# A change to a kernel

A Trainium2 kernel in Tile. Each change is traced through the code before it is run; then its result is given, and at the end why.

## The inputs

From the reference program:

~~~python
D_MODEL = 1024
BATCH = 1
SEQ = 256
DEPTH = 2
N_MIXERS = 2
N_ATTN_LAYERS = (DEPTH + 1) // 2
N_SSM_LAYERS = DEPTH // 2
D_FF = 2816
ATTN_HEADS = 16
ATTN_HEAD_DIM = 64
KV_RANK = 256
IDX_HEADS = 8
IDX_HEAD_DIM = 64
TOPK_MAX = 256
Q_BLOCK = 128
ATTN_Q_DIM = ATTN_HEADS * ATTN_HEAD_DIM
ATTN_IN = ATTN_Q_DIM + KV_RANK + IDX_HEADS * IDX_HEAD_DIM + IDX_HEAD_DIM + IDX_HEADS
SSM_INNER = 2 * D_MODEL
SSM_HEAD_DIM = 64
SSM_HEADS = SSM_INNER // SSM_HEAD_DIM
SSM_GROUPS = 4
SSM_STATE = 128
SSM_CONV = 4
SSM_CHUNK = 128
SSM_CONV_DIM = SSM_INNER + 2 * SSM_GROUPS * SSM_STATE
SSM_IN = SSM_INNER + SSM_CONV_DIM + SSM_HEADS
DEEPNORM_ALPHA = (2.0 * DEPTH) ** 0.25
DEEPNORM_BETA = (8.0 * DEPTH) ** -0.25
LN_EPS = 1e-5
RMS_EPS = 1e-6
kernel_name = 'hybrid_dsa_ssd_macaron_deepnorm'
~~~

The reference program's inputs, by name, type and shape:

~~~text
x: float32 [1, 256, 1024]
ln_g: float32 [2, 3, 1024]
ln_b: float32 [2, 3, 1024]
ffn1_w_in: float32 [2, 1024, 5632]
ffn1_w_out: float32 [2, 2816, 1024]
ffn2_w_in: float32 [2, 1024, 5632]
ffn2_w_out: float32 [2, 2816, 1024]
attn_w_in: float32 [1, 1024, 1864]
attn_kv_norm: float32 [1, 256]
attn_w_uk: float32 [1, 16, 64, 256]
attn_w_uv: float32 [1, 16, 256, 64]
attn_w_out: float32 [1, 1024, 1024]
ssm_w_in: float32 [1, 1024, 5152]
ssm_conv_w: float32 [1, 4, 3072]
ssm_conv_b: float32 [1, 3072]
ssm_dt_bias: float32 [1, 32]
ssm_a_log: float32 [1, 32]
ssm_d: float32 [1, 32]
ssm_norm_g: float32 [1, 2048]
ssm_w_out: float32 [1, 2048, 1024]
~~~

## The kernel

This version passes the check below. Parts that the changes do not touch are left out, as marked.

~~~python
from contextlib import ExitStack
import numpy as np
import concourse.bass as bass
import concourse.tile as tile
from concourse import mybir
from concourse._compat import with_exitstack
from concourse.masks import make_identity
F32 = mybir.dt.float32
F32R = mybir.dt.float32r
AF = mybir.ActivationFunctionType
ALU = mybir.AluOpType
AX = mybir.AxisListType
D = 1024
SEQ = 256
DEPTH = 2
DK = D // 128
FF = 2816
NJ = FF // 128
HEADS = 16
HD = 64
KVR = 256
IH = 8
TOPK = 64
INNER = 2048
SH = 32
SG = 4
ALPHA = (2.0 * DEPTH) ** 0.25
LN_EPS = 1e-5
RMS_EPS = 1e-6
MASKED = -1e30
TAKEN = -3e38
OQ, OC, OQI, OKI, OWI = 0, 1024, 1280, 1792, 1856
OZ, OXS, OB, OCC, ODT = 0, 2048, 4096, 4608, 5120
NA_ATTN = KVR + IH + HD
def chunk_units(cols, per):
    return [(k, min(per, DK - k), cols) for k in range(0, DK, per)]
def ffn_units(ws, wi, wo, wide, lag):
    def colblk(c0):
        return wi[:, c0:c0 + 128]
    def ktile(blk):
        n = blk.shape[1]
        return blk.reshape(DK, 128, n).transpose(1, 0, 2)
    def out_unit(j):
        ws.append(wo[j * 128:(j + 1) * 128])
# ... lines 45 to 55 left out
    for j in range(NJ - lag, NJ):
        out_unit(j)
def a_units(ws, blk, per):
    t = blk.reshape(DK, 128, -1).transpose(1, 0, 2)
    for k in range(0, DK, per):
        n = min(per, DK - k)
        ws.append(t[:, k:k + n].reshape(128, -1))
def b_units(ws, wi, c0, n):
    for c in range(c0, c0 + n * 128, 128):
        ws.append(wi[:, c:c + 128].reshape(DK, 128, 128).transpose(1, 0, 2).reshape(128, -1))
def attn_units(ws, wi, uk, uv, wo):
    blk = np.concatenate([wi[:, OC:OC + KVR], wi[:, OWI:OWI + IH], wi[:, OKI:OKI + HD]], axis=1)
    a_units(ws, blk, 3)
    a_units(ws, wi[:, OQ:OQ + 512], 2)
    b_units(ws, wi, OQI, 4)
    b_units(ws, wi, OQ + 512, 4)
    ukt = uk.transpose(2, 0, 1).reshape(KVR, HEADS * HD)
    uvt = uv.transpose(1, 0, 2).reshape(KVR, HEADS * HD)
    for w in (ukt, uvt):
        for r in range(2):
            ws.append(w[r * 128:(r + 1) * 128])
    for k in range(8):
        ws.append(wo[k * 128:(k + 1) * 128])
def ssd_units(ws, wi, wo):
    def zcol(g):
        return wi[:, OZ + g * 512:OZ + (g + 1) * 512]
    def out(g):
        for k in range(4 * g, 4 * g + 4):
            ws.append(wo[k * 128:(k + 1) * 128])
    blk = np.concatenate([wi[:, ODT:ODT + SH], zcol(0)], axis=1)
    a_units(ws, blk[:, :272], 3)
    a_units(ws, blk[:, 272:], 3)
    a_units(ws, zcol(1), 2)
    b_units(ws, wi, OB, 8)
    b_units(ws, wi, OXS, 4)
    for g in range(2):
        a_units(ws, zcol(g + 2), 2)
        b_units(ws, wi, OXS + (g + 1) * 512, 4)
    out(0)
    b_units(ws, wi, OXS + 3 * 512, 4)
    for g in range(1, SG):
        out(g)
WIDE = 2
LAG = 6
def all_units(v):
    ws = []
    ffn_units(ws, v['ffn1_w_in'][0], v['ffn1_w_out'][0], WIDE, LAG)
    attn_units(ws, v['attn_w_in'][0], v['attn_w_uk'][0], v['attn_w_uv'][0], v['attn_w_out'][0])
    ffn_units(ws, v['ffn2_w_in'][0], v['ffn2_w_out'][0], WIDE, LAG)
    ffn_units(ws, v['ffn1_w_in'][1], v['ffn1_w_out'][1], WIDE, LAG)
    ssd_units(ws, v['ssm_w_in'][0], v['ssm_w_out'][0])
    ffn_units(ws, v['ffn2_w_in'][1], v['ffn2_w_out'][1], WIDE, LAG)
    return ws
class Weights:
    def __init__(self, nc, raw_tile, split_pool, src, widths, slots, raws):
        self.nc, self.raw_tile, self.sp, self.src = nc, raw_tile, split_pool, src
        self.widths, self.slots, self.raws = widths, slots, raws
        self.offs = np.concatenate([[0], np.cumsum(np.array(widths) * 128)]).tolist()
        self.n = len(widths)
        self.loaded = self.made = self.done = 0
        self.raw, self.hl = {}, {}
    def load(self):
        u = self.loaded
        w = self.widths[u]
        t = self.raw_tile("raw")
        self.nc.sync.dma_start(t[:, :w], bass.AP(tensor=self.src.tensor, offset=self.offs[u],
                                                 ap=[[w, 128], [1, w]]))
        self.raw[u] = t
        self.loaded += 1
    def make(self, pool=False):
        nc, u = self.nc, self.made
        while self.loaded <= u:
            self.load()
        w = self.widths[u]
        raw = self.raw.pop(u)
        h = self.sp.tile([128, 1024], F32R, name=f"wh{u}", tag="wh", bufs=self.slots)
        lo = self.sp.tile([128, 1024], F32R, name=f"wl{u}", tag="wl", bufs=self.slots)
        nc.scalar.copy(h[:, :w], raw[:, :w])
        (nc.gpsimd if pool else nc.vector).tensor_sub(lo[:, :w], raw[:, :w], h[:, :w].bitcast(F32))
        self.hl[u] = (h, lo)
        self.made += 1
        self.prefetch()
    def prefetch(self):
        while self.loaded < self.n and self.loaded < self.made + self.raws:
            self.load()
    def pump(self, n=1, pool=False):
        while n and self.made < self.n and self.made < self.done + self.slots:
            self.make(pool)
            n -= 1
    def get(self, u):
        while self.made <= u:
            assert self.made < self.done + self.slots, (u, self.done)
            self.make()
        return self.hl[u]
    def retire(self, upto):
        while self.done < upto:
            self.hl.pop(self.done, None)
            self.done += 1
def head_banks(n, per):
    return [[b + p + 2 * i for i in range(per)] for b in range(0, n, 2 * per) for p in range(2)]
def bcast_rows(ap, off, n):
    return bass.AP(tensor=ap.tensor, offset=ap.offset + off, ap=[[0, 128], [1, n]])
@with_exitstack
def trunk_kernel(ctx: ExitStack, tc: tile.TileContext, widths, x, ln_g, ln_b, wts, kvg, convp,
                 dt_bias, a_log, d_skip, norm_g, out):
    nc = tc.nc
    SLOTS, RAWS = 10, 4
    consts = ctx.enter_context(tc.tile_pool(name="consts", bufs=1))
    ring = ctx.enter_context(tc.tile_pool(name="ring", bufs=1))
    wk = ctx.enter_context(tc.tile_pool(name="wk", bufs=1))
    dram = ctx.enter_context(tc.tile_pool(name="dram", bufs=1, space=bass.MemoryType.DRAM))
    psum = ctx.enter_context(tc.tile_pool(name="psum", bufs=1, space=bass.MemoryType.PSUM))
    ctx.enter_context(tc.manual_schedule())
    cnt = [0]
    def nm(s):
        cnt[0] += 1
        return f"{s}_{cnt[0]}"
    def f4(s):
        return wk.tile([128, 1024], F32, name=nm(s), tag="f4", bufs=12)
    def f2(s):
        return wk.tile([128, 512], F32, name=nm(s), tag="f2", bufs=9)
    def f1(s):
        return wk.tile([128, 256], F32, name=nm(s), tag="f1", bufs=6)
    def r2(s):
        return wk.tile([128, 512], F32R, name=nm(s), tag="r2", bufs=10)
    def tiny(s, n=32):
        return wk.tile([128, n], F32, name=nm(s), tag=f"tiny{n}", bufs=14 if n == 32 else 4)
    def consts_w(s):
        return wk.tile([128, 64], F32, name=nm(s), tag="sp" + s, bufs=1)
    def pmm():
        return psum.tile([128, 512], F32, name=nm("pmm"), tag="pmm", bufs=2)
    def ptr():
        return psum.tile([128, 512], F32, name=nm("ptr"), tag="ptr", bufs=2)
    W = Weights(nc, f4, ring, wts, widths, SLOTS, RAWS)
    xs_ = []
    for t in range(2):
        xt = consts.tile([128, D], F32, name=f"x{t}")
        nc.sync.dma_start(xt, x[0, t * 128:(t + 1) * 128, :])
        xs_.append(xt)
    for _ in range(RAWS):
        W.load()
    ident = consts.tile([128, 128], F32, name="ident")
    make_identity(nc, ident)
    tri = consts.tile([128, 128], F32, name="tri")
    nc.gpsimd.memset(tri, 1.0)
    nc.gpsimd.affine_select(tri, tri, pattern=[[1, 128]], compare_op=ALU.is_ge, fill=0.0,
                            base=0, channel_multiplier=-1)
    after = consts.tile([128, 128], F32, name="after")
    nc.gpsimd.memset(after, 1.0)
    nc.gpsimd.affine_select(after, after, pattern=[[-1, 128]], compare_op=ALU.is_gt, fill=0.0,
                            base=0, channel_multiplier=1)
    cbias = consts.tile([128, 128], F32, name="cbias")
    nc.gpsimd.memset(cbias, 0.0)
    nc.gpsimd.affine_select(cbias, cbias, pattern=[[-1, 128]], compare_op=ALU.is_ge, fill=MASKED,
                            base=0, channel_multiplier=1)
    mhalf = consts.tile([128, 1], F32, name="mhalf")
    nc.gpsimd.memset(mhalf, -0.5)
    kvg_sb = consts.tile([128, 2], F32, name="kvg_sb")
    nc.gpsimd.dma_start(kvg_sb, kvg)
    convp_sb = consts.tile([128, 5, 24], F32, name="convp_sb")
    nc.gpsimd.dma_start(convp_sb, convp)
    dtb = consts.tile([128, SH], F32, name="dtb")
    nc.gpsimd.dma_start(dtb, bcast_rows(dt_bias, 0, SH))
    al = consts.tile([128, SH], F32, name="al")
    nc.gpsimd.dma_start(al, bcast_rows(a_log, 0, SH))
    dsk = consts.tile([128, SH], F32, name="dsk")
    nc.gpsimd.dma_start(dsk, bcast_rows(d_skip, 0, SH))
    def rsqrt_pool(src, eps):
        n = src.shape[1]
        e = tiny("rse")
        nc.gpsimd.tensor_scalar(e[:, :n], src, float(eps), None, op0=ALU.add)
        o = tiny("rs")
        nc.gpsimd.tensor_tensor(o[:, :n], e[:, :n], mhalf.to_broadcast([128, n]) if n > 1 else mhalf, op=ALU.pow)
        return o[:, :n]
    def split_psum(H, L, ps):
        nc.scalar.copy(H, ps)
        nc.vector.tensor_sub(L, ps, H.bitcast(F32))
    def mm3(ps, lh, ll, rh, rl, first, last):
        nc.tensor.matmul(ps, lh, rh, start=first, stop=False)
        nc.tensor.matmul(ps, lh, rl, start=False, stop=False)
        nc.tensor.matmul(ps, ll, rh, start=False, stop=last)
    class XT:
        def __init__(self):
            self.H = wk.tile([128, DK, SEQ], F32R, name=nm("xTH"), tag="xTH", bufs=1)
            self.L = wk.tile([128, DK, SEQ], F32R, name=nm("xTL"), tag="xTL", bufs=1)
        def fill(self, t):
            for hf in range(2):
                ps = ptr()
                for i in range(4):
                    k = 4 * hf + i
                    nc.tensor.transpose(ps[:, i * 128:(i + 1) * 128], xs_[t][:, k * 128:(k + 1) * 128], ident)
                sl = (slice(None), slice(4 * hf, 4 * hf + 4), slice(t * 128, (t + 1) * 128))
                split_psum(self.H[sl], self.L[sl], ps.rearrange("p (k t) -> p k t", k=4))
    def load_ln(i):
        g, b = f4("lng"), f4("lnb")
        nc.gpsimd.dma_start(g, bcast_rows(ln_g, i * D, D))
        nc.gpsimd.dma_start(b, bcast_rows(ln_b, i * D, D))
        return g, b
    def layernorm(t, acc, c, gb):
        g, b = gb
        st = tiny("st", 16)
        for hf in range(2):
            sl = slice(hf * 512, (hf + 1) * 512)
            nc.vector.scalar_tensor_tensor(xs_[t][:, sl], acc[hf], c / ALPHA, xs_[t][:, sl],
                                           op0=ALU.mult, op1=ALU.add)
            nc.vector.bn_stats(st[:, hf * 6:hf * 6 + 6], xs_[t][:, sl])
        mv = tiny("mv", 16)
        nc.vector.bn_aggr(mv[:, :2], st[:, :12].rearrange("p (a b) -> p a b", a=2))
        rstd = rsqrt_pool(mv[:, 1:2], LN_EPS / ALPHA ** 2)
        for hf in range(2):
            sl = slice(hf * 512, (hf + 1) * 512)
            nc.vector.scalar_tensor_tensor(xs_[t][:, sl], xs_[t][:, sl], mv[:, 0:1], g[:, sl],
                                           op0=ALU.subtract, op1=ALU.mult)
            nc.vector.scalar_tensor_tensor(xs_[t][:, sl], xs_[t][:, sl], rstd, b[:, sl],
                                           op0=ALU.mult, op1=ALU.add)
    def accs(only=None):
        return {t: [psum.tile([128, 512], F32, name=nm("acc"), tag=f"acc{t}{h}", bufs=1) for h in range(2)]
                for t in range(2) if only in (None, t)}
    def proj_a(ps, xT, t, u0, n, per, retire, k0=0, k1=DK):
        for k in range(k0, k1):
            H, L = W.get(u0 + k // per)
            c = (k % per) * n
            sl = slice(t * 128, (t + 1) * 128)
            mm3(ps, xT.H[:, k, sl], xT.L[:, k, sl], H[:, c:c + n], L[:, c:c + n], k == 0, k == DK - 1)
            if retire and (k % per == per - 1 or k == DK - 1):
                W.retire(u0 + k // per + 1)
    def proj_b(ps, xT, u):
        H, L = W.get(u)
        for k in range(DK):
            c = slice(k * 128, (k + 1) * 128)
            mm3(ps, H[:, c], L[:, c], xT.H[:, k, :], xT.L[:, k, :], k == 0, k == DK - 1)
        W.retire(u + 1)
    def out_k(acc, t, lh, ll, u, first, last):
        H, L = W.get(u)
        for hf in range(2):
            c = slice(hf * 512, (hf + 1) * 512)
            mm3(acc[t][hf], lh, ll, H[:, c], L[:, c], first, last)
    def tail(acc, c, gb, ks, u, lhs, first, last):
        n = len(ks)
        nxt = None
        for t in range(2):
            for hf in range(2):
                for i, k in enumerate(ks):
                    H, L = W.get(u + i)
                    cs = slice(hf * 512, (hf + 1) * 512)
                    mm3(acc[t][hf], *lhs(k, t), H[:, cs], L[:, cs], first and i == 0, i == n - 1)
                    if t and hf:
                        W.retire(u + i + 1)
                        if i < n - 2:
                            W.pump(1, i % 2 == 1)
            if t and not last:
                nxt = XT()
                nxt.fill(0)
            layernorm(t, acc[t], c, gb)
            if not t:
                W.pump(8)
        return nxt
    def ffn(xT, u0, ln_i, last=False):
        W.raws = 7
        u = u0
        hH, hL = {}, {}
        for w in range(WIDE):
            hH[w], hL[w] = r2("hH"), r2("hL")
        def wide_post(t, w, ps):
            sil = f1("sil")
            nc.scalar.activation(sil, ps[:, :256], AF.Silu)
            h = f1("h")
            nc.vector.tensor_mul(h, ps[:, 256:], sil)
            return h
        def wide_tr(t, w, h):
            pt = ptr()
            for i in range(2):
                nc.tensor.transpose(pt[:, i * 128:(i + 1) * 128], h[:, i * 128:(i + 1) * 128], ident)
            v = pt[:, :256].rearrange("p (j t) -> p j t", j=2)
            sl = (slice(None), slice(None), slice(t * 128, (t + 1) * 128))
            split_psum(hH[w].rearrange("p (j t) -> p j t", j=2)[sl],
                       hL[w].rearrange("p (j t) -> p j t", j=2)[sl], v)
        pend = None
        for t in range(2):
            for w in range(WIDE):
                ps = pmm()
                proj_a(ps, xT, t, u + 4 * w, 512, 2, t == 1, 0, 5)
                if t == 0 and w == WIDE - 1:
                    xT.fill(1)
                proj_a(ps, xT, t, u + 4 * w, 512, 2, t == 1, 5)
                h = wide_post(t, w, ps)
                if pend:
                    wide_tr(*pend)
                pend = (t, w, h)
                if t:
                    W.pump(4)
        u += 4 * WIDE
        acc = accs()
        def lhs(j, t):
            s = slice((j % 2) * 256 + t * 128, (j % 2) * 256 + (t + 1) * 128)
            return hH[j // 2][:, s], hL[j // 2][:, s]
        for j in range(2 * WIDE, NJ):
            ps = pmm()
            proj_b(ps[:, :256], xT, u)
            if pend:
                wide_tr(*pend)
                pend = None
            W.pump(2)
            proj_b(ps[:, 256:], xT, u + 1)
            u += 2
            sil = f1("sil")
            nc.scalar.activation(sil, ps[:, :256], AF.Silu)
            h = f1("h")
            nc.vector.tensor_mul(h, ps[:, 256:], sil)
            if j % 2 == 0:
                hH[j // 2], hL[j // 2] = r2("hH"), r2("hL")
            s = slice((j % 2) * 256, (j % 2 + 1) * 256)
            nc.scalar.copy(hH[j // 2][:, s], h)
            nc.vector.tensor_sub(hL[j // 2][:, s], h, hH[j // 2][:, s].bitcast(F32))
            W.pump(2)
            if j >= LAG:
                jj = j - LAG
# ... lines 373 to 377 left out
        gb = load_ln(ln_i)
        return u + LAG, tail(acc, 0.5, gb, list(range(NJ - LAG, NJ)), u, lhs, False, last)
    def attention(xT, u, ln_i):
        qT = [f4("qT") for _ in range(2)]
        kiT = f1("kiT")
        cT = [r2("cT") for _ in range(2)]
        wsc = [tiny("wsc") for _ in range(2)]
        qv = [q.rearrange("p (k t) -> p k t", k=4) for q in qT]
# ... lines 386 to 400 left out
        def q_wide(t):
            ps = pmm()
            proj_a(ps, xT, t, uq, 512, 2, t == 1)
            qs[t] = f2("qs")
            nc.scalar.copy(qs[t], ps)
# ... lines 406 to 420 left out
        def q_tr(t):
            pt = ptr()
            for i in range(4):
                nc.tensor.transpose(pt[:, i * 128:(i + 1) * 128], qs[t][:, i * 128:(i + 1) * 128], ident)
            nc.scalar.copy(qv[0][:, :, t * 128:(t + 1) * 128], pt.rearrange("p (k t) -> p k t", k=4))
        def b_tile(dst, uu):
            ps = pmm()
            proj_b(ps[:, :256], xT, uu)
            nc.scalar.copy(dst, ps[:, :256])
            W.pump(1)
# ... lines 431 to 435 left out
        W.raws = 4
# ... lines 437 to 451 left out
        def scores(t):
            nk = 128 * (t + 1)
            sc = f1("sc")
            per = 512 // nk
            for hs in head_banks(IH, per):
                ps = ptr()
                for i, h in enumerate(hs):
                    p0 = (h % 2) * 64
                    nc.tensor.matmul(ps[:, i * nk:(i + 1) * nk],
                                     qiT[p0:p0 + 64, (h // 2) * 256 + t * 128:(h // 2) * 256 + (t + 1) * 128],
                                     kiT[p0:p0 + 64, :nk], start=True, stop=True)
                r = f2("ridx")
                nc.scalar.activation(r, ps, AF.Relu, scale=HD ** -0.5)
                for i, h in enumerate(hs):
                    if h == 0:
                        if t:
                            nc.vector.tensor_scalar(sc[:, :128], r[:, :128], wsc[t][:, 0:1], None, op0=ALU.mult)
                        nc.vector.scalar_tensor_tensor(sc[:, nk - 128:nk], r[:, nk - 128:nk], wsc[t][:, 0:1], cbias,
                                                       op0=ALU.mult, op1=ALU.add)
                    else:
                        nc.vector.scalar_tensor_tensor(sc[:, :nk], r[:, i * nk:(i + 1) * nk], wsc[t][:, h:h + 1],
                                                       sc[:, :nk], op0=ALU.mult, op1=ALU.add)
            score.append(sc)
        def topk(t, r0, r1):
            nk = 128 * (t + 1)
            sc = score[t]
            for r in range(r0, r1):
                m8 = tiny("m8")
                nc.vector.max(out=m8[:, :8], in_=sc[:, :nk])
                nc.vector.match_replace(out=sc[:, :nk], in_to_replace=m8[:, :8], in_values=sc[:, :nk],
                                        imm_value=TAKEN)
            if r1 == TOPK // 8:
                m = f1("mb")
                nc.vector.tensor_scalar(m[:, :nk], sc[:, :nk], -2e38, -MASKED, op0=ALU.is_gt, op1=ALU.mult)
                nc.vector.tensor_sub(m[:, nk - 128:nk], m[:, nk - 128:nk], cbias)
                mb.append(m)
        scores(0)
        scores(1)
        for i in range(4):
            topk(i // 2, 4 * (i % 2), 4 * (i % 2) + 4)
            b_tile(qv[1][:, i, :], u + i)
        u += 4
        kT = [f4("kT") for _ in range(2)]
        wk0, wk1 = W.get(u), W.get(u + 1)
        for m2 in range(4):
            ps = pmm()
            for i in range(2):
                m = 2 * m2 + i
                for r, (H, L) in enumerate((wk0, wk1)):
                    c = slice(m * 128, (m + 1) * 128)
                    rs = slice(r * 256, (r + 1) * 256)
                    mm3(ps[:, i * 256:(i + 1) * 256], H[:, c], L[:, c], cT[0][:, rs], cT[1][:, rs], r == 0, r == 1)
            nc.scalar.copy(kT[m2 // 2][:, (m2 % 2) * 512:(m2 % 2 + 1) * 512], ps)
        u += 2
        W.retire(u)
        v = [f4("v") for _ in range(2)]
        wv0, wv1 = W.get(u), W.get(u + 1)
        for t in range(2):
            for hf in range(2):
                ps = pmm()
                c = slice(hf * 512, (hf + 1) * 512)
                for r, (H, L) in enumerate((wv0, wv1)):
                    s = slice(r * 256 + t * 128, r * 256 + (t + 1) * 128)
                    mm3(ps, cT[0][:, s], cT[1][:, s], H[:, c], L[:, c], r == 0, r == 1)
                nc.scalar.copy(v[t][:, c], ps)
        u += 2
        W.retire(u)
        acc = accs(0)
        sums = [tiny("sums") for _ in range(2)]
        rsum = [tiny("rsum") for _ in range(2)]
        o = [f4("o") for _ in range(2)]
        oT, po = {}, {}
        def logits(t, hs):
            nk, per = 128 * (t + 1), len(hs)
            ps = pmm()
            for i, h in enumerate(hs):
                p0 = (h % 2) * 64
                hp = h // 2
                nc.tensor.matmul(ps[:, i * nk:(i + 1) * nk],
                                 qv[hp // 4][p0:p0 + 64, hp % 4, t * 128:(t + 1) * 128],
                                 kT[hp // 4][p0:p0 + 64, (hp % 4) * 256:(hp % 4) * 256 + nk],
                                 start=True, stop=True)
            lg = f2("lg")
            lv = lg.rearrange("p (h k) -> p h k", h=per)
            nc.vector.scalar_tensor_tensor(lv, ps.rearrange("p (h k) -> p h k", h=per), -(HD ** -0.5),
                                           mb[t][:, None, :nk].to_broadcast([128, per, nk]),
                                           op0=ALU.mult, op1=ALU.add)
            mx = tiny("mx")
            nc.vector.tensor_reduce(mx[:, :per], lv, axis=AX.X, op=ALU.min)
            return lg, lv, mx
        def exps(t, hs, lg, lv, mx):
            for i, h in enumerate(hs):
                nc.scalar.activation(lv[:, i, :], lv[:, i, :], AF.Exp, bias=mx[:, i:i + 1], scale=-1.0,
                                     accum_out=sums[t][:, h:h + 1])
        def p_tr(lg, lv, mx):
            pt = ptr()
            for i in range(4):
                nc.tensor.transpose(pt[:, i * 128:(i + 1) * 128], lg[:, i * 128:(i + 1) * 128], ident)
            pT = f2("pT")
            nc.scalar.copy(pT, pt)
            return pT
        def pv(t, hs, pT):
            hf = hs[0] // 8
            if hs[0] % 8 == 0:
                po[hf] = psum.tile([128, 512], F32, name=nm("po"), tag=f"acc1{hf}", bufs=1)
            for i, h in enumerate(hs):
                for kt in range(t + 1):
                    nc.tensor.matmul(po[hf][:, (h % 8) * 64:(h % 8 + 1) * 64],
                                     pT[:, (i * (t + 1) + kt) * 128:(i * (t + 1) + kt + 1) * 128],
                                     v[kt][:, h * 64:(h + 1) * 64], start=kt == 0, stop=kt == t)
            if hs[-1] % 8 == 7:
                s8 = slice(hf * 8, hf * 8 + 8)
                nc.vector.reciprocal(rsum[t][:, s8], sums[t][:, s8])
                nc.vector.tensor_mul(o[t][:, hf * 512:(hf + 1) * 512].rearrange("p (h d) -> p h d", h=8),
                                     po[hf].rearrange("p (h d) -> p h d", h=8),
                                     rsum[t][:, s8][:, :, None].to_broadcast([128, 8, 64]))
        def o_tr(t, hf):
            pt = ptr()
            for i in range(4):
                k = hf * 4 + i
                nc.tensor.transpose(pt[:, i * 128:(i + 1) * 128], o[t][:, k * 128:(k + 1) * 128], ident)
            oT[t, hf] = (r2("oH"), r2("oL"))
            split_psum(*oT[t, hf], pt)
        def lhs(k, t):
            s = slice((k % 4) * 128, (k % 4 + 1) * 128)
            H, L = oT[t, k // 4]
            return H[:, s], L[:, s]
        banks = [(t, hs) for t in range(2) for hs in head_banks(HEADS, 512 // (128 * (t + 1)))]
        lgs = {}
        lead = 2
        for i in range(len(banks) + lead):
            j = i - lead
            if j >= 0:
                pT = p_tr(*lgs.pop(j))
            if i < len(banks):
                lgs[i] = logits(*banks[i])
            if j >= 0:
                pv(*banks[j], pT)
            if i < len(banks):
                exps(*banks[i], *lgs[i])
            if i >= 4:
                W.pump(1)
            if j == 4:
                o_tr(0, 0)
            if j == 5:
                o_tr(0, 1)
        return u + 8, attn_tail(acc, load_ln(ln_i), u, lhs, o_tr)
    def attn_tail(acc, gb, u, lhs, o_tr):
        for hf in range(2):
            for k in range(8):
                H, L = W.get(u + k)
                cs = slice(hf * 512, (hf + 1) * 512)
                mm3(acc[0][hf], *lhs(k, 0), H[:, cs], L[:, cs], k == 0, k == 7)
            if hf == 0:
                o_tr(1, 0)
            else:
                o_tr(1, 1)
        layernorm(0, acc[0], 1.0, gb)
        W.pump(8)
        acc1 = accs(1)[1]
        for hf in range(2):
            for k in range(8):
                H, L = W.get(u + k)
                cs = slice(hf * 512, (hf + 1) * 512)
                mm3(acc1[hf], *lhs(k, 1), H[:, cs], L[:, cs], k == 0, k == 7)
                if hf:
                    W.retire(u + k + 1)
                    if k < 6:
                        W.pump(1, k % 2 == 1)
        nxt = XT()
        nxt.fill(0)
        layernorm(1, acc1, 1.0, gb)
        return nxt
    def ssd(xT, u, ln_i):
        zs = {}
        dtr = consts_w("dtr")
        dt, abc, acs = consts_w("dt"), tiny("abc"), {}
        adt = consts_w("adt")
        scr = dram.tile([2, SH, 128], F32, name="scr")
        def softplus():
            p = nc.gpsimd
            ab, r, rr, s = (consts_w(n) for n in ("ab", "r", "rr", "s"))
            e = ab
            p.tensor_scalar(ab, dtr, 0.0, None, op0=ALU.min)
            p.tensor_scalar(dt, dtr, 0.0, None, op0=ALU.max)
            p.tensor_sub(ab, ab, dt)
            nc.scalar.activation(e, ab, AF.Exp)
# ... lines 639 to 648 left out
            p.tensor_add(dt, dt, s)
            p.tensor_scalar(adt, dt, -1.0, None, op0=ALU.mult)
            for t in range(2):
                v = adt[:, t * 32:(t + 1) * 32]
                p.tensor_mul(v, v, abc)
        dend, eacs = tiny("dend"), tiny("eacs")
        def cumsums():
            pt = ptr()
            for t in range(2):
                v = adt[:, t * 32:(t + 1) * 32]
                nc.tensor.matmul(pt[:, t * 32:(t + 1) * 32], tri, v, start=True, stop=True)
                nc.tensor.matmul(pt[:32, 128 + t * 128:256 + t * 128], v, tri, start=True, stop=True)
            nc.tensor.matmul(pt[:, 64:96], after, adt[:, :32], start=True, stop=True)
            at = f1("at")
            nc.vector.tensor_copy(at[:32], pt[:32, 128:384])
            nc.gpsimd.dma_start(scr.rearrange("t h l -> h t l"), at[:32].rearrange("p (t l) -> p t l", t=2))
            for t in range(2):
                acs[t] = tiny("acs")
                nc.vector.tensor_copy(acs[t], pt[:, t * 32:(t + 1) * 32])
            nc.scalar.activation(dend, pt[:, 64:96], AF.Exp)
            nc.scalar.activation(eacs, pt[:, 32:64], AF.Exp)
        W.raws = 4
        for g in range(2):
            zs[g] = f4("zs")
        def z0(t):
            for c in range(2):
                ps = pmm()
                proj_a(ps[:, :272], xT, t, u + 3 * c, 272, 3, t == 1)
                if c == 0:
                    nc.vector.tensor_add(dtr[:, t * 32:(t + 1) * 32], ps[:, :32], dtb)
                    nc.scalar.activation(zs[0][:, t * 512:t * 512 + 240], ps[:, 32:272], AF.Silu)
                else:
                    nc.scalar.activation(zs[0][:, t * 512 + 240:t * 512 + 512], ps[:, :272], AF.Silu)
        def z_tok(g, t, uu, hook=None):
            ps = pmm()
            for k0 in (0, 4):
                if k0 and hook:
                    hook()
                proj_a(ps, xT, t, uu, 512, 2, t == 1, k0, k0 + 4)
                if k0:
                    nc.scalar.activation(zs[g][:, t * 512:(t + 1) * 512], ps, AF.Silu)
                yield
        z0(0)
        for _ in z_tok(1, 0, u + 6, lambda: xT.fill(1)):
            pass
        z0(1)
        softplus()
        W.pump(3)
        for _ in z_tok(1, 1, u + 6):
            pass
        u += 10
        bT, cTt = f4("bT"), f4("cTt")
        late = []
        def flush():
            while late:
                nc.scalar.activation(*late.pop(0), AF.Silu)
        def conv(ps, i, out_t):
            w = convp_sb
            a = f1("cv")
            nc.scalar.activation(a, ps[:, :256], AF.Identity, bias=w[:, 4, i:i + 1], scale=w[:, 3, i:i + 1])
            flush()
            for s in range(1, 4):
                nc.vector.scalar_tensor_tensor(a[:, s:], ps[:, :256 - s], w[:, 3 - s, i:i + 1], a[:, s:],
                                               op0=ALU.mult, op1=ALU.add)
            late.append((out_t, a))
        for i in range(8):
            ps = pmm()
            proj_b(ps[:, :256], xT, u + i)
            dst = bT if i < 4 else cTt
            conv(ps, 16 + i, dst[:, (i % 4) * 256:(i % 4 + 1) * 256])
            W.pump(2)
            if i == 5:
                cumsums()
        u += 8
        cbm = f4("cbm")
        btok = f2("btok")
        def b_tr():
            pt = ptr()
            for g in range(SG):
                nc.tensor.transpose(pt[:, g * 128:(g + 1) * 128], bT[:, g * 256:g * 256 + 128], ident)
            nc.scalar.copy(btok, pt)
        def cb(t):
            pt = ptr()
            for g in range(SG):
                c = slice(g * 256 + t * 128, g * 256 + (t + 1) * 128)
                nc.tensor.matmul(pt[:, g * 128:(g + 1) * 128], bT[:, c], cTt[:, c], start=True, stop=True)
            nc.vector.tensor_mul(cbm[:, t * 512:(t + 1) * 512].rearrange("p (g l) -> p g l", g=SG),
                                 pt.rearrange("p (g l) -> p g l", g=SG),
                                 tri[:, None, :].to_broadcast([128, SG, 128]))
        acc = accs()
        def hv(ap):
            return ap.rearrange("p (h d) -> p h d", h=8)
        def hb(ap, g):
            return ap[:, g * 8:(g + 1) * 8][:, :, None].to_broadcast([128, 8, 64])
        M, xsT, ngr = {}, {}, {}
        def decay_load(t, g):
            M[t, g] = f4("M")
            nc.gpsimd.dma_start(M[t, g], scr[t:t + 1, g * 8:(g + 1) * 8, :].rearrange("o h l -> o (h l)")
                                .to_broadcast([128, 1024]))
        def decay_seg(t, g):
            m = M[t, g]
            for h in range(8):
                hs = slice(h * 128, (h + 1) * 128)
                nc.vector.tensor_scalar(m[:, hs], m[:, hs], acs[t][:, g * 8 + h:g * 8 + h + 1], 0.0,
                                        op0=ALU.subtract, op1=ALU.min)
        def decay_exp(t, g):
            nc.scalar.activation(M[t, g], M[t, g], AF.Exp)
        def decay_cb(t, g):
            mv = M[t, g].rearrange("p (h l) -> p h l", h=8)
            nc.vector.tensor_mul(mv, mv, cbm[:, None, t * 512 + g * 128:t * 512 + (g + 1) * 128]
                                 .to_broadcast([128, 8, 128]))
        yT = {}
        def load_ng(g):
            ngr[g] = f2("ngr")
            nc.gpsimd.dma_start(ngr[g], bcast_rows(norm_g, g * 512, 512))
        def chain(g):
            y, xd, ss, st = {}, {}, {}, None
            def a(t):
                pt = ptr()
                for i in range(4):
                    nc.tensor.transpose(pt[:, i * 128:(i + 1) * 128], xsT[g][i][:, t * 128:(t + 1) * 128], ident)
                xd[t] = f2("xtok")
                nc.scalar.copy(xd[t], pt)
                y[t] = f2("xdt")
                nc.gpsimd.tensor_mul(hv(y[t]), hv(xd[t]), hb(dt[:, t * 32:(t + 1) * 32], g))
                nc.gpsimd.tensor_mul(hv(xd[t]), hv(xd[t]), hb(dsk, g))
            def diag(t):
                m = M.pop((t, g))
                py = ptr()
                for h in range(8):
                    nc.tensor.matmul(py[:, h * 64:(h + 1) * 64], m[:, h * 128:(h + 1) * 128],
                                     y[t][:, h * 64:(h + 1) * 64], start=True, stop=True)
                return py
            def gate(t, py):
                nc.vector.tensor_add(y[t], py, xd[t])
                nc.vector.tensor_mul(y[t], y[t], zs[g][:, t * 512:(t + 1) * 512])
            def square(t):
                ss[t] = tiny("ss")
                nc.scalar.activation(xd[t], y[t], AF.Square, accum_out=ss[t][:, 0:1])
            def root(t):
                nc.vector.tensor_scalar(ss[t][:, 1:2], ss[t][:, 0:1], 1.0 / 512, None, op0=ALU.mult)
                ss[t] = rsqrt_pool(ss[t][:, 1:2], RMS_EPS)
            def norm(t):
                nc.vector.scalar_tensor_tensor(y[t], y[t], ss[t], ngr[g], op0=ALU.mult, op1=ALU.mult)
            def y_tr(t):
                pt = ptr()
                for i in range(4):
                    nc.tensor.transpose(pt[:, i * 128:(i + 1) * 128], y[t][:, i * 128:(i + 1) * 128], ident)
                yT[g, t] = (r2("yH"), r2("yL"))
                split_psum(*yT[g, t], pt)
            nxt = g + 1 < SG
            flush()
            a(0)
            yield
            a(1)
            xe = f2("xe")
            nc.vector.tensor_mul(hv(xe), hv(y[0]), hb(dend, g))
            yield
            py = diag(0)
            pst = ptr()
            nc.tensor.matmul(pst, btok[:, g * 128:(g + 1) * 128], xe, start=True, stop=True)
            st = f2("st")
            nc.scalar.copy(st, pst)
            gate(0, py)
            if nxt:
                decay_load(0, g + 1)
            yield
            po = ptr()
            nc.tensor.matmul(po, cTt[:, g * 256 + 128:g * 256 + 256], st, start=True, stop=True)
# ... lines 818 to 828 left out
            root(1)
            yield
            if nxt:
                decay_seg(0, g + 1)
            norm(1)
            y_tr(0)
            yield
            if nxt:
                decay_seg(1, g + 1)
                decay_exp(0, g + 1)
                decay_exp(1, g + 1)
                load_ng(g + 1)
            y_tr(1)
            yield
            if nxt:
                decay_cb(0, g + 1)
                decay_cb(1, g + 1)
            yield
        def xs_tiles(g, uu):
            xsT[g] = []
            for i in range(4):
                ps = pmm()
                proj_b(ps[:, :256], xT, uu + i)
                o = wk.tile([128, 256], F32, name=nm("xsT"), tag="xsT", bufs=5)
                conv(ps, g * 4 + i, o)
                xsT[g].append(o)
                W.pump(1)
                yield
        def z_pieces(g, uu):
            zs[g] = f4("zs")
            for t in range(2):
                for _ in z_tok(g, t, uu):
                    W.pump(1)
                    yield
        def out_pieces(g, uu):
            for i in range(4):
                for t in range(2):
                    H, L = yT[g, t]
                    s = slice(i * 128, (i + 1) * 128)
                    out_k(acc, t, H[:, s], L[:, s], uu + i, g == 0 and i == 0, False)
                W.retire(uu + i + 1)
                W.pump(1)
                yield
        plan = [[(z_pieces, 2), (xs_tiles, 1)], [(z_pieces, 3), (xs_tiles, 2)],
                [(out_pieces, 0), (xs_tiles, 3)], [(out_pieces, 1), (out_pieces, 2)]]
        def fillers(g):
            nonlocal u
            for f, gg in plan[g]:
                uu = u
                u += 4
                yield from f(gg, uu)
        load_ng(0)
        decay_load(0, 0)
        decay_load(1, 0)
        for i, _ in enumerate(xs_tiles(0, u)):
            if i == 0:
                b_tr()
                decay_seg(0, 0)
                decay_seg(1, 0)
            if i == 1:
                cb(0)
                cb(1)
                decay_exp(0, 0)
                decay_exp(1, 0)
            if i == 2:
                decay_cb(0, 0)
                decay_cb(1, 0)
        u += 4
        for g in range(SG):
            c, f = chain(g), fillers(g)
            live = True
            while live:
                live = False
                for it in (f, c):
                    if next(it, 1) is None:
                        live = True
        def lhs(k, t):
            H, L = yT[SG - 1, t]
            s = slice(k * 128, (k + 1) * 128)
            return H[:, s], L[:, s]
        gb = load_ln(ln_i)
        return u + 4, tail(acc, 1.0, gb, list(range(4)), u, lhs, False, False)
    xT = XT()
    xT.fill(0)
    u, xT = ffn(xT, 0, 0)
    u, xT = attention(xT, u, 1)
    u, xT = ffn(xT, u, 2)
    u, xT = ffn(xT, u, 3)
    u, xT = ssd(xT, u, 4)
    u, _ = ffn(xT, u, 5, True)
    assert u == W.n, (u, W.n)
    for t in range(2):
        nc.sync.dma_start(out[0, t * 128:(t + 1) * 128, :], xs_[t])
_ARGS = ['x', 'ln_g', 'ln_b', 'wts', 'kvg', 'convp', 'dt_bias', 'a_log', 'd_skip', 'norm_g']
def kernel(**inputs):
    import concourse.bacc as _bacc
# ... lines 925 to 940 left out
    for name in _ARGS:
        a = np.ascontiguousarray(host[name])
        arrays[f"in_{name}_dram"] = a
        args.append(nc.dram_tensor(f"in_{name}_dram", a.shape, _mybir.dt.from_np(a.dtype),
                                   kind="ExternalInput").ap())
    args.append(nc.dram_tensor("out_0_dram", (1, SEQ, D), _mybir.dt.from_np(np.dtype('float32')),
# ... lines 947 to 952 left out
~~~

## The check

Each version is built for the chip and then run in the instruction-level simulator with its race detector on. The run must end, and the outputs must be finite and agree with the reference within bounds. A version can fail by a data race, a semaphore race, a deadlock, NaN or inf, wrong values, a read of memory that it has not written, or a refusal by the build. The simulator fills memory that was never written with NaN and refuses most reads of bytes that still belong to an earlier tile. Tile gives a tile its slot at its first write; tiles of one tag take their slots in the order in which the code first writes them, while other ready work may be reordered; a deadlock over slots is found when the kernel is built.

## Change 1, to the kernel above

~~~diff
--- before.py
+++ after.py
@@ -68,12 +68,13 @@
     a_units(ws, blk, 3)
     a_units(ws, wi[:, OQ:OQ + 512], 2)
     b_units(ws, wi, OQI, 4)
-    b_units(ws, wi, OQ + 512, 4)
+    b_units(ws, wi, OQ + 512, 2)
     ukt = uk.transpose(2, 0, 1).reshape(KVR, HEADS * HD)
     uvt = uv.transpose(1, 0, 2).reshape(KVR, HEADS * HD)
     for w in (ukt, uvt):
         for r in range(2):
             ws.append(w[r * 128:(r + 1) * 128])
+    b_units(ws, wi, OQ + 768, 2)
     for k in range(8):
         ws.append(wo[k * 128:(k + 1) * 128])
 def ssd_units(ws, wi, wo):
@@ -112,7 +113,7 @@
         self.widths, self.slots, self.raws = widths, slots, raws
         self.offs = np.concatenate([[0], np.cumsum(np.array(widths) * 128)]).tolist()
         self.n = len(widths)
-        self.loaded = self.made = self.done = 0
+        self.loaded = self.made = self.done = self.pool_every = 0
         self.raw, self.hl = {}, {}
     def load(self):
         u = self.loaded
@@ -131,6 +132,7 @@
         h = self.sp.tile([128, 1024], F32R, name=f"wh{u}", tag="wh", bufs=self.slots)
         lo = self.sp.tile([128, 1024], F32R, name=f"wl{u}", tag="wl", bufs=self.slots)
         nc.scalar.copy(h[:, :w], raw[:, :w])
+        pool = pool or (self.pool_every and u % self.pool_every == 0)
         (nc.gpsimd if pool else nc.vector).tensor_sub(lo[:, :w], raw[:, :w], h[:, :w].bitcast(F32))
         self.hl[u] = (h, lo)
         self.made += 1
@@ -151,8 +153,8 @@
         while self.done < upto:
             self.hl.pop(self.done, None)
             self.done += 1
-def head_banks(n, per):
-    return [[b + p + 2 * i for i in range(per)] for b in range(0, n, 2 * per) for p in range(2)]
+def head_banks(n, per, base=0):
+    return [[base + b + p + 2 * i for i in range(per)] for b in range(0, n, 2 * per) for p in range(2)]
 def bcast_rows(ap, off, n):
     return bass.AP(tensor=ap.tensor, offset=ap.offset + off, ap=[[0, 128], [1, n]])
 @with_exitstack
@@ -192,8 +194,8 @@
         xt = consts.tile([128, D], F32, name=f"x{t}")
         nc.sync.dma_start(xt, x[0, t * 128:(t + 1) * 128, :])
         xs_.append(xt)
-    for _ in range(RAWS):
-        W.load()
+        for _ in range(2):
+            W.load()
     ident = consts.tile([128, 128], F32, name="ident")
     make_identity(nc, ident)
     tri = consts.tile([128, 128], F32, name="tri")
@@ -279,12 +281,13 @@
             mm3(ps, xT.H[:, k, sl], xT.L[:, k, sl], H[:, c:c + n], L[:, c:c + n], k == 0, k == DK - 1)
             if retire and (k % per == per - 1 or k == DK - 1):
                 W.retire(u0 + k // per + 1)
-    def proj_b(ps, xT, u):
+    def proj_b(ps, xT, u, retire=True):
         H, L = W.get(u)
         for k in range(DK):
             c = slice(k * 128, (k + 1) * 128)
             mm3(ps, H[:, c], L[:, c], xT.H[:, k, :], xT.L[:, k, :], k == 0, k == DK - 1)
-        W.retire(u + 1)
+        if retire:
+            W.retire(u + 1)
     def out_k(acc, t, lh, ll, u, first, last):
         H, L = W.get(u)
         for hf in range(2):
@@ -310,7 +313,7 @@
             if not t:
                 W.pump(8)
         return nxt
-    def ffn(xT, u0, ln_i, last=False):
+    def ffn(xT, u0, ln_i, first=False, last=False):
         W.raws = 7
         u = u0
         hH, hL = {}, {}
@@ -330,20 +333,37 @@
             sl = (slice(None), slice(None), slice(t * 128, (t + 1) * 128))
             split_psum(hH[w].rearrange("p (j t) -> p j t", j=2)[sl],
                        hL[w].rearrange("p (j t) -> p j t", j=2)[sl], v)
-        pend = None
-        for t in range(2):
+        def wide(t, w, ps, k0, k1):
+            proj_a(ps, xT, t, u + 4 * w, 512, 2, t == 1, k0, k1)
+        pend = []
+        def finish(t, w, ps):
+            h = wide_post(t, w, ps)
+            if pend:
+                wide_tr(*pend.pop())
+            pend.append((t, w, h))
+        if first:
+            W.pump(2)
+            xT.fill(1)
+            W.pump(6)
             for w in range(WIDE):
-                ps = pmm()
-                proj_a(ps, xT, t, u + 4 * w, 512, 2, t == 1, 0, 5)
-                if t == 0 and w == WIDE - 1:
-                    xT.fill(1)
-                proj_a(ps, xT, t, u + 4 * w, 512, 2, t == 1, 5)
-                h = wide_post(t, w, ps)
-                if pend:
-                    wide_tr(*pend)
-                pend = (t, w, h)
-                if t:
-                    W.pump(4)
+                ps = [pmm(), pmm()]
+                for k in range(0, DK, 2):
+                    for t in range(2):
+                        wide(t, w, ps[t], k, k + 2)
+                for t in range(2):
+                    finish(t, w, ps[t])
+                W.pump(4)
+        else:
+            for t in range(2):
+                for w in range(WIDE):
+                    ps = pmm()
+                    wide(t, w, ps, 0, 5)
+                    if t == 0 and w == WIDE - 1:
+                        xT.fill(1)
+                    wide(t, w, ps, 5, DK)
+                    finish(t, w, ps)
+                    if t:
+                        W.pump(4)
         u += 4 * WIDE
         acc = accs()
         def lhs(j, t):
@@ -353,8 +373,7 @@
             ps = pmm()
             proj_b(ps[:, :256], xT, u)
             if pend:
-                wide_tr(*pend)
-                pend = None
+                wide_tr(*pend.pop())
             W.pump(2)
             proj_b(ps[:, 256:], xT, u + 1)
             u += 2
@@ -487,35 +506,45 @@
                 mb.append(m)
         scores(0)
         scores(1)
-        for i in range(4):
-            topk(i // 2, 4 * (i % 2), 4 * (i % 2) + 4)
-            b_tile(qv[1][:, i, :], u + i)
-        u += 4
         kT = [f4("kT") for _ in range(2)]
-        wk0, wk1 = W.get(u), W.get(u + 1)
-        for m2 in range(4):
+        v = [f4("v") for _ in range(2)]
+        uk, uv, uo = u + 2, u + 4, u + 8
+        def q_tile(i):
+            ps = pmm()
+            proj_b(ps[:, :256], xT, u + i if i < 2 else u + 4 + i, False)
+            nc.scalar.copy(qv[1][:, i, :], ps[:, :256])
+        def k_pair(m2):
             ps = pmm()
             for i in range(2):
                 m = 2 * m2 + i
-                for r, (H, L) in enumerate((wk0, wk1)):
+                for r in range(2):
+                    H, L = W.get(uk + r)
                     c = slice(m * 128, (m + 1) * 128)
                     rs = slice(r * 256, (r + 1) * 256)
                     mm3(ps[:, i * 256:(i + 1) * 256], H[:, c], L[:, c], cT[0][:, rs], cT[1][:, rs], r == 0, r == 1)
             nc.scalar.copy(kT[m2 // 2][:, (m2 % 2) * 512:(m2 % 2 + 1) * 512], ps)
-        u += 2
-        W.retire(u)
-        v = [f4("v") for _ in range(2)]
-        wv0, wv1 = W.get(u), W.get(u + 1)
-        for t in range(2):
-            for hf in range(2):
-                ps = pmm()
-                c = slice(hf * 512, (hf + 1) * 512)
-                for r, (H, L) in enumerate((wv0, wv1)):
-                    s = slice(r * 256 + t * 128, r * 256 + (t + 1) * 128)
-                    mm3(ps, cT[0][:, s], cT[1][:, s], H[:, c], L[:, c], r == 0, r == 1)
-                nc.scalar.copy(v[t][:, c], ps)
-        u += 2
-        W.retire(u)
+        def v_half(t, hf):
+            ps = pmm()
+            c = slice(hf * 512, (hf + 1) * 512)
+            for r in range(2):
+                H, L = W.get(uv + r)
+                s = slice(r * 256 + t * 128, r * 256 + (t + 1) * 128)
+                mm3(ps, cT[0][:, s], cT[1][:, s], H[:, c], L[:, c], r == 0, r == 1)
+            nc.scalar.copy(v[t][:, c], ps)
+        topk(0, 0, 4)
+        q_tile(0)
+        W.retire(u + 1)
+        W.pump(1, True)
+        topk(0, 4, 8)
+        q_tile(1)
+        W.retire(u + 2)
+        W.pump(1, True)
+        topk(1, 0, 4)
+        k_pair(0)
+        k_pair(1)
+        v_half(0, 0)
+        topk(1, 4, 8)
+        v_half(1, 0)
         acc = accs(0)
         sums = [tiny("sums") for _ in range(2)]
         rsum = [tiny("rsum") for _ in range(2)]
@@ -576,7 +605,22 @@
             s = slice((k % 4) * 128, (k % 4 + 1) * 128)
             H, L = oT[t, k // 4]
             return H[:, s], L[:, s]
-        banks = [(t, hs) for t in range(2) for hs in head_banks(HEADS, 512 // (128 * (t + 1)))]
+        def out_part(k, hf, t):
+            H, L = W.get(uo + k)
+            cs = slice(hf * 512, (hf + 1) * 512)
+            mm3(acc[t][hf], *lhs(k, t), H[:, cs], L[:, cs], k == 0, k == 7)
+        def out_both(k, t):
+            for hf in range(2):
+                out_part(k, hf, t)
+        def free_q():
+            W.retire(uo)
+            W.pump(2)
+        banks = [(t, hs) for hf in range(2) for t in range(2)
+                 for hs in head_banks(8, 512 // (128 * (t + 1)), 8 * hf)]
+        fill = [lambda: k_pair(2), lambda: k_pair(3), lambda: v_half(0, 1), lambda: v_half(1, 1),
+                lambda: q_tile(2), lambda: (q_tile(3), free_q())]
+        fill += [lambda k=k: out_both(k, 0) for k in range(8)]
+        fill_at = {2: 1, 3: 1, 4: 1, 5: 1, 6: 1, 7: 1, 9: 1, 10: 1, 11: 1, 12: 1, 13: 2}
         lgs = {}
         lead = 2
         for i in range(len(banks) + lead):
@@ -585,43 +629,35 @@
                 pT = p_tr(*lgs.pop(j))
             if i < len(banks):
                 lgs[i] = logits(*banks[i])
+            for _ in range(fill_at.get(i, 0)):
+                fill.pop(0)()
             if j >= 0:
                 pv(*banks[j], pT)
             if i < len(banks):
                 exps(*banks[i], *lgs[i])
             if i >= 4:
                 W.pump(1)
-            if j == 4:
-                o_tr(0, 0)
-            if j == 5:
-                o_tr(0, 1)
-        return u + 8, attn_tail(acc, load_ln(ln_i), u, lhs, o_tr)
-    def attn_tail(acc, gb, u, lhs, o_tr):
+            if j in (2, 6, 8):
+                o_tr(*{2: (0, 0), 6: (1, 0), 8: (0, 1)}[j])
+        gb = load_ln(ln_i)
+        for f in fill:
+            f()
+        layernorm(0, acc[0], 1.0, gb)
+        acc.update(accs(1))
+        for k in range(4):
+            out_both(k, 1)
+        o_tr(1, 1)
         for hf in range(2):
-            for k in range(8):
-                H, L = W.get(u + k)
-                cs = slice(hf * 512, (hf + 1) * 512)
-                mm3(acc[0][hf], *lhs(k, 0), H[:, cs], L[:, cs], k == 0, k == 7)
-            if hf == 0:
-                o_tr(1, 0)
-            else:
-                o_tr(1, 1)
-        layernorm(0, acc[0], 1.0, gb)
-        W.pump(8)
-        acc1 = accs(1)[1]
-        for hf in range(2):
-            for k in range(8):
-                H, L = W.get(u + k)
-                cs = slice(hf * 512, (hf + 1) * 512)
-                mm3(acc1[hf], *lhs(k, 1), H[:, cs], L[:, cs], k == 0, k == 7)
+            for k in range(4, 8):
+                out_part(k, hf, 1)
                 if hf:
-                    W.retire(u + k + 1)
-                    if k < 6:
-                        W.pump(1, k % 2 == 1)
+                    W.retire(uo + k + 1)
+                    if k < 7:
+                        W.pump(1, k == 5)
         nxt = XT()
         nxt.fill(0)
-        layernorm(1, acc1, 1.0, gb)
-        return nxt
+        layernorm(1, acc[1], 1.0, gb)
+        return uo + 8, nxt
     def ssd(xT, u, ln_i):
         zs = {}
         dtr = consts_w("dtr")
@@ -659,15 +695,16 @@
                 nc.tensor.matmul(pt[:, t * 32:(t + 1) * 32], tri, v, start=True, stop=True)
                 nc.tensor.matmul(pt[:32, 128 + t * 128:256 + t * 128], v, tri, start=True, stop=True)
             nc.tensor.matmul(pt[:, 64:96], after, adt[:, :32], start=True, stop=True)
+            nc.scalar.activation(dend, pt[:, 64:96], AF.Exp)
+            nc.scalar.activation(eacs, pt[:, 32:64], AF.Exp)
             at = f1("at")
             nc.vector.tensor_copy(at[:32], pt[:32, 128:384])
             nc.gpsimd.dma_start(scr.rearrange("t h l -> h t l"), at[:32].rearrange("p (t l) -> p t l", t=2))
             for t in range(2):
                 acs[t] = tiny("acs")
                 nc.vector.tensor_copy(acs[t], pt[:, t * 32:(t + 1) * 32])
-            nc.scalar.activation(dend, pt[:, 64:96], AF.Exp)
-            nc.scalar.activation(eacs, pt[:, 32:64], AF.Exp)
         W.raws = 4
+        W.pool_every = 3
         for g in range(2):
             zs[g] = f4("zs")
         def z0(t):
@@ -688,6 +725,8 @@
                 if k0:
                     nc.scalar.activation(zs[g][:, t * 512:(t + 1) * 512], ps, AF.Silu)
                 yield
+        W.pump(1, True)
+        W.pump(8)
         z0(0)
         for _ in z_tok(1, 0, u + 6, lambda: xT.fill(1)):
             pass
@@ -716,9 +755,9 @@
             proj_b(ps[:, :256], xT, u + i)
             dst = bT if i < 4 else cTt
             conv(ps, 16 + i, dst[:, (i % 4) * 256:(i % 4 + 1) * 256])
-            W.pump(2)
             if i == 5:
                 cumsums()
+            W.pump(2)
         u += 8
         cbm = f4("cbm")
         btok = f2("btok")
@@ -799,8 +838,10 @@
             nxt = g + 1 < SG
             flush()
             a(0)
+            decay_cb(0, g)
             yield
             a(1)
+            decay_cb(1, g)
             xe = f2("xe")
             nc.vector.tensor_mul(hv(xe), hv(y[0]), hb(dend, g))
             yield
@@ -839,10 +880,6 @@
                 decay_exp(1, g + 1)
                 load_ng(g + 1)
             y_tr(1)
-            yield
-            if nxt:
-                decay_cb(0, g + 1)
-                decay_cb(1, g + 1)
             yield
         def xs_tiles(g, uu):
             xsT[g] = []
@@ -883,16 +920,13 @@
         for i, _ in enumerate(xs_tiles(0, u)):
             if i == 0:
                 b_tr()
-                decay_seg(0, 0)
-                decay_seg(1, 0)
             if i == 1:
                 cb(0)
                 cb(1)
-                decay_exp(0, 0)
-                decay_exp(1, 0)
-            if i == 2:
-                decay_cb(0, 0)
-                decay_cb(1, 0)
+            if i >= 2:
+                decay_seg(i - 2, 0)
+        decay_exp(0, 0)
+        decay_exp(1, 0)
         u += 4
         for g in range(SG):
             c, f = chain(g), fillers(g)
@@ -907,15 +941,16 @@
             s = slice(k * 128, (k + 1) * 128)
             return H[:, s], L[:, s]
         gb = load_ln(ln_i)
+        W.pool_every = 0
         return u + 4, tail(acc, 1.0, gb, list(range(4)), u, lhs, False, False)
     xT = XT()
     xT.fill(0)
-    u, xT = ffn(xT, 0, 0)
+    u, xT = ffn(xT, 0, 0, first=True)
     u, xT = attention(xT, u, 1)
     u, xT = ffn(xT, u, 2)
     u, xT = ffn(xT, u, 3)
     u, xT = ssd(xT, u, 4)
-    u, _ = ffn(xT, u, 5, True)
+    u, _ = ffn(xT, u, 5, last=True)
     assert u == W.n, (u, W.n)
     for t in range(2):
         nc.sync.dma_start(out[0, t * 128:(t + 1) * 128, :], xs_[t])
~~~

### Trace

**Step 1. Hunks in order.**
- `attn_units`: second-half Q blocks are split. Two come before `ukt`/`uvt` and two (`OQ + 768`) come after; total unchanged.
- `Weights`: `pool_every` starts at 0 and sends some `lo` subtractions to gpsimd.
- `head_banks`: gains `base`.
- Start: two loads after each x DMA (sync queue, tag f4).
- `proj_b`: gains `retire`.
- `ffn`: gains `first`, which interleaves t over both pmm banks; `pend` becomes a list.
- Attention: `q_tile`, `k_pair`, `v_half` replace the straight blocks; `banks` is reordered by half; `fill`/`fill_at` spread work over the loop; the tail is inlined.
- ssd: Exp of `dend`/`eacs` moves earlier; pumps are added; `decay_cb` moves into `chain`; `decay_seg`/`decay_exp` move.
- Call sites: `first=True`, `last=True`.

**Step 2. Weight order.** Does each consumer index its own unit? With u at the first second-half Q block, the units are Q at u, u+1; uk at u+2, u+3; uv at u+4, u+5; Q at u+6, u+7; wo from u+8. `q_tile` uses `u + i if i < 2 else u + 4 + i`, giving u, u+1, u+6, u+7. `uk, uv, uo = u + 2, u + 4, u + 8` match. Blocks `OQ + 768` are Q columns 6 and 7 of eight, which are `qv[1]` indices 2 and 3. The return `uo + 8` equals the old end.

**Step 3. Weight slots.** Can `get` assert, or a make precede the last reader of its slot? After `W.retire(u + 2)`, done is u+2, so units up to u+11 may be made. `q_tile(3)` needs u+7. `free_q` retires to u+8, so up to u+17 may be made, and wo ends at u+15. Every `k_pair` and `v_half` precedes `free_q` in `fill`. The slots hold.

**Step 4. `ffn(first=True)`.** Two pmm tiles are live with bufs=2; `finish` reads both before the next w claims them. For each k pair t=0 runs before t=1, and only t=1 retires, so no unit is dropped before its last reader. `start` comes at k==0 in each bank and the two banks are separate. `pump(2)` plus `pump(6)` makes 8 of 10 slots, exactly the 8 wide units. `pend` runs (0,0), (1,0), (0,1), (1,1), and the last is drained in the j loop. `xT.fill(1)` comes before the first t=1 read. Closed.

**Step 5. Banks by hand.** For hf=0: t=0 gives [0,2,4,6], [1,3,5,7] as banks 0, 1; t=1 gives [0,2], [1,3], [4,6], [5,7] as banks 2 to 5. For hf=1: bank 6 is t=0, [8,10,12,14]; bank 7 is [9,11,13,15]; banks 8 to 11 are the t=1 pairs. There are 12 banks, and the loop runs i from 0 to 13.

`pv` opens `po[hf]` when `hs[0] % 8 == 0` (banks 0, 2, 6, 8) and closes it at 1, 5, 7, 11, so each group is opened and evacuated once.

**Step 6. `fill_at` by hand.** i=2 `k_pair(2)`, i=3 `k_pair(3)`, i=4 `v_half(0, 1)`, i=5 `v_half(1, 1)`, i=6 `q_tile(2)`, i=7 `q_tile(3)` with `free_q`, i=9 to 12 `out_both` 0 to 3, i=13 `out_both` 4 and 5; 6 and 7 follow the loop.

Are the oT tiles ready? `o_tr(0, 0)` runs at j=2 (i=4), after `pv` closes bank 1 at j=1. `o_tr(0, 1)` runs at j=8 (i=10), after bank 7. `out_both(0)` at i=9 reads oT[0, 0]; `out_both(4)` at i=13 reads oT[0, 1]. Both exist. `o_tr(1, 0)` at j=6 follows bank 5.

Are kT and v ready? kT[0] comes from `k_pair(0)` and `(1)` before the loop. Bank 6 is the first to use kT[1], finished at i=3. v columns 512 up are finished at i=5, while `pv` of bank 6 is at i=8. Closed.

**Step 7. Is `qv[1]` ready for bank 6?** Inside one trip the order is `lgs[i] = logits(*banks[i])`, then `for _ in range(fill_at.get(i, 0)): fill.pop(0)()`. At i=6, logits runs first with t=0 and hs = [8,10,12,14]. There `hp = h // 2` gives 4, 5, 6, 7, and the operand is `qv[hp // 4][p0:p0 + 64, hp % 4, t * 128:(t + 1) * 128]`, so `qv[1]` indices 0, 1, 2, 3.

Indices 0 and 1 were written by `q_tile(0)` and `q_tile(1)` before the loop. Index 2 is written by `q_tile(2)`, which is emitted in this same trip only after logits. Index 3 is written at i=7, again after that trip's logits. So heads 12 and 14 read columns 512 to 639 and 768 to 895 of the second qT tile before any write to them. Bank 7 then reads index 3 for head 15 before `q_tile(3)`.

Could another line write these bytes? `q_tr` writes only `qv[0]`; `q_wide` covers the first 512 columns of Q. The old loop's `b_tile(qv[1][:, i, :], u + i)`, which covered all four indices before logits, is removed. Some attention lines are left out, but they are not touched by the change, and the removed loop plus the `OQ + 768` units account for these columns.

Could ordering rescue it? A dependency is tracked from earlier accesses, so the later write merely waits for the read (a write after a read). It cannot move ahead.

The qT tile sits in a tag f4 slot. That tag has 12 buffers, cycled by raw weights and layernorm rows through the first ffn, so the slot's bytes in those columns still belong to an earlier tile.

**Step 8. Remaining PSUM and SBUF.** `acc` uses acc00 and acc01 while po uses acc10 and acc11; `acc.update(accs(1))` comes after po's last read. r2 peaks at six oH/oL tiles once cT is finished after `v_half(1, 1)`. Neither is an earlier fault.

**Step 9. ssd.** The pool subtraction reads raw, h and lo, all in SBUF, so the Trainium skill's rule that GpSimd cannot touch PSUM is kept. `decay_cb(0, g)` follows `decay_exp` for g=0 in the printed order, and for later g the exp comes in the previous chain. `cbm` is written at i==1. `diag(0)` comes after both `decay_cb` calls. The moved Exp reads of pt follow its matmuls. `softplus` and `chain` are partly left out, but nothing printed points to a fault.

**Step 10. Weighing.** The only fault found is step 7. It is certain on every schedule, because the writer follows the reader in program order. Attention comes before ssd, so it is met early. The simulator should refuse the read of bytes not written under the qT tile. Forecast: failure by a read of unwritten or stale memory at the logits of bank 6.

Verdict before the run: it reads memory that it has not written, or goes out of bounds (chance of passing: 3 in 100).

### Result

The version read memory that it had not written, or went out of bounds.

~~~text
RuntimeError: Attempt to read data for sbuf tensor qT_199_2058 (id: 328) accessed memory that's potentially conflicting with
  - raw_188_2009 (line 176, id: 317)
~~~

## Trying a fix

Step 7 found it: `qT_199_2058` is the tile behind `qv[1]`, and bank 6's `logits` reads its two quarters that `q_tile(2)` and `q_tile(3)` have yet to write; those bytes still count as `raw_188_2009`'s. Both writers need to precede trip `i=6`.

~~~diff
--- before.py
+++ after.py
@@ -618,6 +618,6 @@
         banks = [(t, hs) for hf in range(2) for t in range(2)
                  for hs in head_banks(8, 512 // (128 * (t + 1)), 8 * hf)]
-        fill = [lambda: k_pair(2), lambda: k_pair(3), lambda: v_half(0, 1), lambda: v_half(1, 1),
-                lambda: q_tile(2), lambda: (q_tile(3), free_q())]
+        fill = [lambda: k_pair(2), lambda: k_pair(3), lambda: q_tile(2), lambda: q_tile(3),
+                lambda: v_half(0, 1), lambda: (v_half(1, 1), free_q())]
         fill += [lambda k=k: out_both(k, 0) for k in range(8)]
         fill_at = {2: 1, 3: 1, 4: 1, 5: 1, 6: 1, 7: 1, 9: 1, 10: 1, 11: 1, 12: 1, 13: 2}
~~~

`q_tile(2)` and `q_tile(3)` now run at `i=4` and `i=5`, ahead of bank 6's `logits`. The second V halves finish at `i=7`, before `pv` needs them at `i=8` and `i=10`. `free_q()` stays at `i=7`, after the last reader of those weights. `cT` lives longer, but two `cT` tiles plus eight `oH`/`oL` tiles fit the ten r2 slots. The main risk is a later fault in ssd that the early stop hid. Chance of passing: 88 in 100.

The patched version passed the check.

The run confirms the new order of the fillers: the refused read is gone and no later fault shows in the simulator; the patched version was not run on a chip. The patch cures the fault rather than quieting the check. No part of the change is given up: the same six fillers fill the same six trips. The two Q tiles move from `i=6` and `i=7` to `i=4` and `i=5`, and the two late V halves move the other way. The writers needed only to precede bank 6's `logits`, not the whole of trip `i=6`, and bank 6, with `t=0`, reads only the first half of each of the two quarters.

## Why change 1 failed

The rule is the check's: a tile takes its slot at its first write, and most reads of bytes in it that still belong to an earlier tile are refused, this one among them. `q_tile(0)`, before the loop, is the tile's first write in the printed code and so gave it its slot; `q_tile(1)` wrote only one more quarter. Before the change, the loop of `b_tile(qv[1][:, i, :], u + i)` wrote all four indices before any `logits`. By the code, a chip would be harmed too: it would use stale bytes as queries (not run).

The trace in hindsight. The forecast was right, and step 7 decided it. Recounted, 12 banks, 14 trips, the fill schedule and the column ranges agree. One slip: step 9 says the pool subtraction "reads raw, h and lo", but it reads `raw` and `h` and writes `lo`; all three are in SBUF, so its conclusion stands. Step 7 leans partly on left-out attention lines, and says so; the message and the run of the patched version bear it out. The result is a refused read of an earlier tile's bytes, not NaN.

To carry over. When work is deferred into filler slots of a loop, list for each trip which operand indices its consumer reads and check that every filler writing them is emitted earlier, including earlier within the same trip.
